# A change to a kernel

A Trainium2 kernel in raw Bass. Each change is traced through the code before it is run; then its result is given, and at the end why.

## The inputs

From the reference program:

~~~python
D_MODEL = 1024
BATCH = 1
SEQ = 256
DEPTH = 2
DEC_BATCH = 8
DEC_SEQ = 8
PAST_LEN = 2048
PAGE_SIZE = 128
N_EVEN = (DEPTH + 1) // 2
N_ODD = DEPTH // 2
NORM_EPS = 1e-6
MLA_HEADS = 8
MLA_NOPE = 64
MLA_ROPE = 32
MLA_V = 64
MLA_Q_RANK = 384
MLA_KV_RANK = 256
MLA_LAT = MLA_KV_RANK + MLA_ROPE
MLA_SCALE = (MLA_NOPE + MLA_ROPE) ** -0.5
ROPE_THETA = 10000.0
Q_BLOCK = 128
RWKV_HEADS = 8
RWKV_HEAD = 64
RWKV_DIM = RWKV_HEADS * RWKV_HEAD
RWKV_W_LORA = 64
RWKV_A_LORA = 64
RWKV_G_LORA = 128
RWKV_PROJ = 3 * RWKV_DIM + RWKV_W_LORA + RWKV_A_LORA + RWKV_G_LORA
RWKV_SPLITS = [RWKV_DIM, 2 * RWKV_DIM, 3 * RWKV_DIM, 3 * RWKV_DIM + RWKV_W_LORA, 3 * RWKV_DIM + RWKV_W_LORA + RWKV_A_LORA]
RWKV_LN_EPS = 64e-5
EVEN_IN = MLA_Q_RANK + MLA_LAT + RWKV_PROJ
EVEN_MIX = MLA_HEADS * MLA_V + RWKV_DIM
GLA_HEADS = 4
GLA_DK = 128
GLA_DV = 256
GLA_KDIM = GLA_HEADS * GLA_DK
GLA_VDIM = GLA_HEADS * GLA_DV
GLA_GATE_RANK = 16
GLA_GATE_NORM = 16.0
GLA_CHUNK = 64
D_FF = 2816
~~~

The reference program's inputs, by name, type and shape:

~~~text
x_prompt: float32 [1, 256, 1024]
x_sample: float32 [8, 8, 1024]
cache_mla: float32 [1, 160, 128, 288]
state_rwkv: float32 [1, 8, 8, 64, 64]
state_rwkv_shift: float32 [1, 8, 1792]
state_gla: float32 [1, 8, 4, 128, 256]
page_table: int32 [8, 16]
norm_mix_even: float32 [1, 1024]
norm_ffn_even: float32 [1, 1024]
w_in_even: float32 [1, 1024, 2464]
mla_q_norm: float32 [1, 384]
mla_kv_norm: float32 [1, 256]
mla_w_uq: float32 [1, 384, 768]
mla_w_uk: float32 [1, 256, 8, 64]
mla_w_uv: float32 [1, 256, 8, 64]
rwkv_mu: float32 [1, 1792]
rwkv_w0: float32 [1, 512]
rwkv_w2: float32 [1, 64, 512]
rwkv_a0: float32 [1, 512]
rwkv_a2: float32 [1, 64, 512]
rwkv_g2: float32 [1, 128, 512]
rwkv_k_k: float32 [1, 8, 64]
rwkv_k_a: float32 [1, 8, 64]
rwkv_r_k: float32 [1, 8, 64]
rwkv_ln_g: float32 [1, 8, 64]
rwkv_ln_b: float32 [1, 8, 64]
w_out_even: float32 [1, 1024, 1024]
ffn_w_gu_even: float32 [1, 1024, 5632]
ffn_w_down_even: float32 [1, 2816, 1024]
norm_mix_odd: float32 [1, 1024]
norm_ffn_odd: float32 [1, 1024]
w_in_odd: float32 [1, 1024, 3088]
gla_a2: float32 [1, 16, 512]
gla_ab: float32 [1, 512]
gla_norm: float32 [1, 4, 256]
w_out_odd: float32 [1, 1024, 1024]
moe_router: float32 [1, 1024, 8]
moe_w_gu: float32 [1, 8, 1024, 7168]
moe_w_down: float32 [1, 8, 3584, 1024]
final_norm: float32 [1024]
~~~

## The kernel

This version passes the check below. Parts that the changes do not touch are left out, as marked.

~~~python
from contextlib import ExitStack
import numpy as np
import concourse.bass as bass
from concourse import mybir
F32 = mybir.dt.float32
F32R = mybir.dt.float32r
I32 = mybir.dt.int32
ALU = mybir.AluOpType
ACT = mybir.ActivationFunctionType
AX_X = mybir.AxisListType.X
P = 128
D = 1024
DC = D // P
SEQ, NB, DS = 256, 8, 8
TOK = SEQ + NB * DS
TILES = [(0, P), (P, P), (2 * P, NB * DS)]
PAST, PAGE = 2048, 128
NPAGE = PAST // PAGE
H = 8
NOPE, ROPE, VD = 64, 32, 64
# ... lines 21 to 32 left out
DFF, DFE = 2816, 3584
NE = 8
# ... lines 35 to 101 left out
    cols, at, parts = {}, 0, []
# ... lines 103 to 110 left out
        self.sem, self.n = sem, 0
def done(eng, ins, sig):
    ins.then_inc(sig.sem, 1)
# ... lines 114 to 116 left out
def model(nc, A, O):
# ... lines 118 to 120 left out
    def sem(name):
        names[0] += 1
        layer_sems.append(nc.alloc_semaphore(f"{name}_{names[0]}"))
        return layer_sems[-1]
# ... lines 125 to 129 left out
    def sbuf(scope, name, shape, dt=F32):
        names[0] += 1
        return scope.enter_context(nc.sbuf_tensor(f"{name}_{names[0]}", shape, dt))
    with ctx:
        CC, _ = constants()
        consts = sbuf(ctx, "consts", [P, sum(n for _, n in CC.values())])
        def C(name, rows=P, lo=0, hi=None):
            at, n = CC[name]
            return consts[0:rows, at + lo:at + (n if hi is None else hi)]
        vecs = sbuf(ctx, "vecs", [P, NVEC])
        def V(name, k=0, n=1):
            return vecs[:, VEC[name][0] + k:VEC[name][0] + k + n]
# ... lines 142 to 172 stand in the diff
            at += n
        assert at <= 768
        r_l9, r_rank, r_mask, r_top = (r_[n].rearrange("p (i e) -> p i e", i=3) for n in (0, 3, 4, 5))
        r_lg = r_l9[:, :, 0:NE]
        r_cmp, r_eq = (r_[n].rearrange("p (i e f) -> p i e f", i=3, e=NE) for n in (1, 2))
        r_cnt, r_over, r_order = r_[6:9]
# ... lines 179 to 183 left out
        ps = [ctx.enter_context(nc.psum_tensor(f"bank{b}", [P, 512], F32)) for b in range(8)]
        dve_order, act_order, pool_order, stored = (Signal(ctx.enter_context(nc.semaphore(x))) for x in (
            "dve_order", "act_order", "pool_order", "stored"))
        def dv(v, ins):
            done(v, ins, dve_order)
# ... lines 189 to 192 left out
        def store(eng, dst, src):
            eng.dma_start(dst, src).then_inc(stored.sem, 16)
            stored.n += 16
        def load(eng, dst, src, sig):
            eng.dma_start(dst, src).then_inc(sig.sem, 16)
            sig.n += 16
        class Linear:
# ... lines 200 to 203 left out
            def pe(self, pe, weights, chunks, rhs, ready=None, rows=None):
                nb = len(self.banks)
                for t in range(self.tiles):
                    if ready:
                        ready(t)
                    if t >= nb:
                        pe.wait_ge(self.act if t % 2 == 0 else self.dve, (t - nb) // 2 + 1)
# ... lines 211 to 225 left out
        def rms_steps(name, src, chunks, gain, dst, width, eps=EPS, bank=7, scratch=None):
# ... lines 227 to 251 left out
        def projection(name, w_dram, pieces, outs, src, norm=None):
            NS, NSP, NBK = 4, 3, 8
            with ExitStack() as st:
# ... lines 255 to 262 left out
                before = [sum(o[4] == outs[n][4] for o in outs[:n]) for n in range(len(outs))]
# ... lines 264 to 274 left out
                with nc.Block() as block:
# ... lines 276 to 294 left out
                    def _(v):
                        if norm:
                            norm[0](v)
                        for i in range(len(pieces)):
                            if i < 2:
                                part = slice(DC // 2 * i, DC // 2 * (i + 1))
# ... lines 301 to 327 left out
        with ExitStack() as ev:
# ... lines 329 to 332 left out
            with ExitStack() as ml:
# ... lines 334 to 343 left out
                with ExitStack() as st:
                    NS, NSP, NBK = 4, 3, 6
# ... lines 346 to 371 left out
                    with nc.Block() as block:
                        @block.sync
                        def _(sp):
                            w = A["w_in_even"][0].rearrange("(c p) n -> p c n", p=P)
                            def load_piece(i):
                                at, n = pieces[i]
                                if i >= NS:
                                    sp.wait_ge(split, i - NS + 1)
                                sp.dma_start(piece_view(ring, i % NS, i), w[:, :, at:at + n]).then_inc(landed[i % NS], 16)
# ... lines 381 to 400 left out
                        def _(t):
                            t.wait_ge(ident_in, 16)
                            for g in range(6):
                                i, half = g // 2, g % 2
# ... lines 405 to 441 left out
                        def _(s):
# ... lines 443 to 447 left out
                            for g in range(0, 6, 2):
                                s.wait_ge(turned, g + 1)
                                i, half = g // 2, g % 2
# ... lines 451 to 478 left out
                        def _(v):
                            for g in range(1, 6, 2):
                                v.wait_ge(turned, g + 1)
                                i, half = g // 2, g % 2
# ... lines 483 to 1009 left out
            with ExitStack() as rk:
# ... lines 1011 to 1286 left out
                with ExitStack() as st:
                    NCH = SEQ // RC
                    YB = (4, 7)
                    ST = sbuf(st, "ST", [P, NCH + 1, 4, RD])
# ... lines 1291 to 1297 left out
                    SN = S0T
# ... lines 1299 to 1396 left out
                            def y_add(c):
                                h0 = 64 * ((c + 1) % 2)
                                v.wait_ge(y_copied, c + 1)
                                v.tensor_tensor(yv[h0:h0 + 64, :, c * RC:(c + 1) * RC], yv[h0:h0 + 64, :, c * RC:(c + 1) * RC],
                                                ps[YB[(c + 1) % 2]][h0:h0 + 64, 0:256].rearrange("p (c t) -> p c t", c=4), ALU.add).then_inc(y_ready, 1)
# ... lines 1402 to 1466 left out
        with ExitStack() as od:
            FC, GU, KG, HALF = DFF // P, DFF // 256, DC // 2, 2048
# ... lines 1469 to 1498 left out
            with ExitStack() as st:
# ... lines 1500 to 1551 left out
                with nc.Block() as block:
# ... lines 1553 to 1582 left out
                    def _(t):
# ... lines 1584 to 1611 left out
                        for i in range(GU0, DN0):
                            g, half = divmod(i - GU0, 2)
# ... lines 1614 to 1631 left out
                        for i in range(DN0, ODD0):
                            half, k0, n = dn[i - DN0]
# ... lines 1634 to 1647 left out
                        for n, (piece, at, width, tile, _) in enumerate(outs):
# ... lines 1649 to 1680 left out
                            bank = ps[4 + n % 4]
# ... lines 1682 to 1705 left out
                    def _(s):
# ... lines 1707 to 1772 left out
                        for k in range(0, DC, 2):
                            s.wait_ge(*taken(len(outs) - DC + k + 1))
                            ins = s.activation(gS[:, k:k + 2, :], gS[:, k:k + 2, :], ACT.Silu)
# ... lines 1776 to 1780 left out
                    def _(v):
# ... lines 1782 to 1834 left out
                        for i in range(3, PIECES):
# ... lines 1836 to 1874 left out
                            if gated:
# ... lines 1876 to 1879 left out
                                for j in range(2):
                                    n = 2 * g + j
                                    v.wait_ge(hhi_ready, n + 1)
                                    v.tensor_tensor(hlo[:, n, :], hT[:, 6 + j, :], hhi[:, n, :].bitcast(F32), ALU.subtract).then_inc(hid_ready, 1)
# ... lines 1884 to 1931 left out
                            if i == ODD0 + 9:
                                for q, (lo, r) in enumerate(TILES):
                                    v.wait_ge(at_full, q + 1)
                                    m = C("gla_T", r, 0, r) if q < 2 else C("sm_T", r, P, P + r)
                                    v.tensor_tensor(AT[0:r, q, :, 0:r], ps[q][0:r, :].rearrange("p (h t) -> p h t", h=GH)[:, :, 0:r],
                                                    m.rearrange("p (o t) -> p o t", o=1).to_broadcast([r, GH, r]), ALU.mult).then_inc(at_free, 1)
                        for wave in range(1, 4):
                            chain(wave)
# ... lines 1940 to 1967 stand in the diff
                whi = sbuf(st, "out_w_hi", [P, NSP, DC * P], F32R)
                wlo = sbuf(st, "out_w_lo", [P, NSP, DC * P], F32R)
# ... lines 1970 to 1992 left out
                def part(buf, n):
# ... lines 1994 to 1996 left out
                def turned(n):
                    i, g = parts[n]
                    if i < 2:
                        return ps[T_BANK[n]][:, :].rearrange("p (c t) -> p c t", c=4)
                    return ps[T_BANK[n]][:, 256 * g:256 * (g + 1)].rearrange("p (d e t) -> p d e t", d=2, e=2)
# ... lines 2002 to 2004 left out
                with nc.Block() as block:
                    @block.sync
                    def _(sp):
                        w_out = A["w_out_odd"][0].rearrange("(c p) n -> p c n", p=P)
                        for i in range(DC):
# ... lines 2010 to 2012 left out
                            if i == NS - 1:
                                sp.dma_start(wr, A["moe_router"][0].rearrange("(c p) e -> p c e", p=P)).then_inc(wr_in, 16)
                                store(sp, O["new_gla_prompt"][0, 0].rearrange("h k v -> k h v"), last_S.rearrange("p (h v) -> p h v", h=GH))
                        for m in range(4):
                            sp.wait_ge(us_taken, 2 * m + 2)
# ... lines 2018 to 2053 stand in the diff
                            m, hp = divmod(s_, 2)
                            t.wait_ge(em_ready, m + 1)
                            if s_ == 0:
                                t.wait_ge(os_act, 4)
                                t.wait_ge(os_dve, 4)
                            else:
                                t.wait_ge(us_taken, s_)
# ... lines 2061 to 2125 left out
                        t.wait_ge(acc_ready, 1)
                        for i, (lo, r) in enumerate(TILES):
                            mm = t.matmul(ps[LB[i]][0:r, NE:NE + 1], acc[:, lo:lo + r], C("ones")[:, 0:1], start=True, stop=True)
# ... lines 2129 to 2139 stand in the diff
                            for q in range(4):
                                mm = t.transpose(ps[RB[n]][0:r, q * P:(q + 1) * P], xg[:, 4 * (n % 2) + q, lo:lo + r], C("ident"))
                            mm.then_inc(rh_full, 1)
# ... lines 2143 to 2155 left out
                            rows(n)
                        t.sem_inc(used, NSM)
# ... lines 2158 to 2237 stand in the diff
                        def split_hi(i):
                            if i >= NSP:
# ... lines 2240 to 2245 left out
                        def mask_rows(m):
                            s.activation(rowEm[:, m, :], rowE[0:64, 2, :], ACT.Copy, scale=C("msel", 64, m, m + 1)).then_inc(em_ready, 1)
                        def gained(m):
# ... lines 2249 to 2257 stand in the diff
                                last = s.activation(oS[i][:, h * DV:(h + 1) * DV], ps[2 * i + h // 2][:, (h % 2) * DV:(h % 2 + 1) * DV], ACT.Square,
                                                    accum_out=ssq[:, 4 * i + h:4 * i + h + 1])
                        ac(s, last)
                        s.activation(root[:, 0:8], ssq[:, 0:8], ACT.Sqrt, bias=C("eps"), scale=1.0 / DV).then_inc(root_ready, 1)
                        s.wait_ge(rr_ready, 1)
                        for i in range(2):
                            for h in range(2):
                                s.activation(oS[i][:, h * DV:(h + 1) * DV], ps[2 * i][:, h * DV:(h + 1) * DV], ACT.Copy,
                                             scale=root[:, 4 * i + h:4 * i + h + 1]).then_inc(os_act, 1)
# ... lines 2267 to 2270 left out
                        s.activation(root[:, 8:10], ssq[:, 8:10], ACT.Sqrt, bias=C("eps"), scale=1.0 / DV).then_inc(root_ready, 1)
                        split_hi(0)
                        s.wait_ge(rr_ready, 2)
                        for hp in range(2):
                            s.activation(oS[2][:, hp * DV:(hp + 1) * DV], ps[4][:, hp * DV:(hp + 1) * DV], ACT.Copy,
                                         scale=root[:, 8 + hp:9 + hp]).then_inc(os_act, 1)
# ... lines 2277 to 2289 left out
                        s.activation(r_rms, r_l9[:, :, NE], ACT.Sqrt, bias=C("eps"), scale=1.0 / D).then_inc(rt_ready, 1)
                        s.wait_ge(rms_ready, 1)
                        for n in range(0, 6, 2):
                            s.wait_ge(rh_full, n + 1)
                            r = TILES[n // 2][1]
                            s.activation(row[0:r, n // 2, 0:512], ps[RB[n]][0:r, :], ACT.Copy, scale=r_rms[0:r, n // 2:n // 2 + 1]).then_inc(rh_act, 1)
                        s.wait_ge(ex_in, 1)
                        for i, (lo, r) in enumerate(TILES):
# ... lines 2298 to 2337 stand in the diff
                            v.wait_ge(hi_ready, i + 1)
                            v.tensor_tensor(wlo[:, i % NSP, :], ring2[:, i % NS, :], whi[:, i % NSP, :].bitcast(F32), ALU.subtract).then_inc(split, 1)
                        def mix(n):
                            v.wait_ge(t_full, min(n + 1, 5))
                            v.tensor_tensor(part(mixT, n), turned(n), part(gS, n), ALU.mult).then_inc(mix_ready, 1)
# ... lines 2343 to 2373 left out
                        for m in range(DC):
# ... lines 2375 to 2385 left out
                            v.tensor_tensor(xT[:, m, :], xT[:, m, :], ps[4 + m % 3][:, 0:TOK], ALU.add).then_inc(x_added, 1)
# ... lines 2387 to 2410 left out
                        dv(v, last)
                        v.tensor_tensor(gate[:, :, 0:NE], r_lg, r_top[:, :, 0:1].to_broadcast([P, 3, NE]), ALU.subtract)
# ... lines 2413 to 2418 stand in the diff
                            v.tensor_scalar(row[0:r, i, 512:D], ps[RB[n]][0:r, :], r_rms[0:r, i:i + 1], None, ALU.mult).then_inc(rh_dve, 1)
                        row_out(1)
                        v.wait_ge(sl_full, 1)
                        for rows, tiles in ((P, slice(0, 2)), (64, slice(2, 3))):
                            dv(v, v.scalar_tensor_tensor(out=slotno[0:rows, tiles, 0:NE], in0=ps[1][0:rows, NE * tiles.start:NE * tiles.stop].rearrange("p (i e) -> p i e", e=NE),
                                                         scalar=-FAR, in1=r_mask[0:rows, tiles, :], op0=ALU.add, op1=ALU.mult))
                            dv(v, v.tensor_scalar(slotno[0:rows, tiles, 0:NE], slotno[0:rows, tiles, 0:NE], FAR, None, ALU.add))
                        for i, (lo, r) in enumerate(TILES):
                            last = v.tensor_scalar(m_sel[0:r, i, :], C("slots", r), slotno[0:r, i, 0:1], 1.0, ALU.is_equal, ALU.mult)
                        last.then_inc(sel_ready, 1)
# ... lines 2429 to 2440 stand in the diff
                                              C("jobno").rearrange("p (j c) -> p j c", j=8), ALU.is_equal))
                        dv(v, v.tensor_tensor(r_tmp, r_OH, C("expert").rearrange("p (o c) -> p o c", o=1).to_broadcast([P, 8, 24]), ALU.mult))
# ... lines 2443 to 2445 left out
                        v.sem_inc(jobs_ready, 1)
                        v.wait_ge(ex_out, 1)
                        for i, (lo, r) in enumerate(TILES):
                            dv(v, v.tensor_scalar(r_top[0:r, i, 1:2], r_top[0:r, i, 1:2], 1.0, None, ALU.add))
# ... lines 2450 to 2458 stand in the diff
                                last = v.tensor_copy(r_g24[0:r, q * NE:(q + 1) * NE], gate[0:r, i, 0:NE])
                            dv(v, last)
# ... lines 2461 to 2463 left out
                            v.tensor_scalar(slotno[0:r, i, NE:16], r_red[0:r, :], FAR, None, ALU.add)
                            dv(v, v.tensor_tensor(r_tmp[0:r, :, :], r_OH[0:r, :, :], r_g24[0:r, :].rearrange("p (o c) -> p o c", o=1).to_broadcast([r, 8, 24]), ALU.mult))
# ... lines 2466 to 2504 stand in the diff
            sq = sbuf(st, "sq", [P, DC, TOK])
            yrow = sbuf(st, "yrow", [P, 3, D])
            n_dve, n_pe, n_act = rms_steps("fin", xT[:, :, :], DC, V("final_norm", 0, 8), hT, D, scratch=sq)
            h_ready, full, f_act, f_dve = (sem(x) for x in ("fin_h", "yrow_full", "yrow_act", "yrow_dve"))
            with nc.Block() as block:
                @block.tensor
                def _(t):
                    n_pe(t)
                    t.wait_ge(h_ready, 1)
# ... lines 2514 to 2528 left out
                def _(v):
                    n_dve(v)
                    v.sem_inc(h_ready, 1)
# ... lines 2532 to 2546 left out
def kernel(**inputs):
# ... lines 2548 to 2550 left out
    arrays, A, O = {}, {}, {}
    for name, a in list(inputs.items()) + [("consts", constants()[1])]:
        a = np.ascontiguousarray(a)
        arrays[f"in_{name}"] = a
        A[name] = nc.dram_tensor(f"in_{name}", a.shape, mybir.dt.from_np(a.dtype), kind="ExternalInput").ap()
    for name, shape in _OUTS:
        O[name] = nc.dram_tensor(f"out_{name}", shape, F32, kind="ExternalOutput").ap()
# ... lines 2558 to 2560 left out
~~~

## The check

Each version is built for the chip and then run in the instruction-level simulator with its race detector on. The run must end, and the outputs must be finite and agree with the reference within bounds. A version can fail by a data race, a semaphore race, a deadlock, NaN or inf, wrong values, a read of memory that it has not written, or a refusal by the build. The simulator fills memory that was never written with NaN and refuses most reads of bytes that still belong to an earlier tile.

## Change 1, to the kernel above

~~~diff
--- before.py
+++ after.py
@@ -142,31 +142,29 @@
         xT = sbuf(ctx, "xT", [P, DC, TOK])
         rstd = sbuf(ctx, "rstd", [P, TOK])
         M_SLOT, NSM, M_EARLY = 2048, 14, 3
-        CAP, CA, CB = 96, 64, 32
+        CAP, SG, SL = 96, 3, 32
         GW, NG, GP = 1024, 4, 8
         FT = DFE // P
         FIRST_DN = 28
         M_PIECES = FIRST_DN + FT // 2
-        TURN_SEL, GATHER = FIRST_DN + 4, {FIRST_DN + 7: 0, FIRST_DN + 9: 1}
+        STATIC = NE - 1
         assert M_PIECES % NSM == 0
         with ExitStack() as mo:
             row = sbuf(mo, "rowH", [P, 3, D])
-            sil = sbuf(mo, "sil", [P, 768])
-            selg = sbuf(mo, "selg", [P, 3, 2 * P])
-            selT = sbuf(mo, "selT", [P, 2, TOK])
-            gslot = sbuf(mo, "gate_of_slot", [P, 2])
-            gjunk = sbuf(mo, "gate_rows", [P, 2, TOK])
-            gap = sbuf(mo, "gap", [P, 3072 - 768 - 6 * P - 4 * TOK - 2])
+            sil = sbuf(mo, "sil", [P, SG, 256])
+            selg = sbuf(mo, "selg", [P, 3, SG, P])
+            selT = sbuf(mo, "selT", [P, SG, TOK])
+            gap = sbuf(mo, "gap", [P, 3072 - SG * 256 - 9 * P - SG * TOK])
             m_ring = sbuf(mo, "ring", [P, NSM, M_SLOT])
             slotno = sbuf(mo, "slotno", [P, 3, MAXJOB])
             gate = sbuf(mo, "gate", [P, 3, MAXJOB])
             jobs = sbuf(mo, "jobs", [1, MAXJOB], I32)
             njobs = sbuf(mo, "njobs", [1, 8], I32)
             m_sel = sbuf(mo, "sel", [P, 3, CAP])
-            m_x = sbuf(mo, "x", [P, DC, CAP])
+            m_x = sbuf(mo, "x", [P, SG, DC, SL])
             hrow = sbuf(mo, "hrow", [P, 768])
-            m_h = sbuf(mo, "hid", [P, FT, CAP])
-            Y = sbuf(mo, "Y", [P, 768])
+            m_h = sbuf(mo, "hid", [P, SG, FT, SL])
+            Y = sbuf(mo, "Y", [P, SG, 256])
         at, r_ = 0, []
         for n in (3 * NE + 3, 192, 192, 3 * NE, 3 * NE, 3 * 8, NE, 24, 24, 24, 24, 8, 4):
             r_.append(hrow[:, at:at + n])
@@ -1940,28 +1938,31 @@
                             odd_take(G0 + wave)
             m_landed = [sem(f"moe_landed{n}") for n in range(NSM)]
             used, jobs_ready = sem("pieces_used"), sem("jobs_ready")
-            (sel_ready, selg_ready, xg_full, x_ready, st_full, gs_ready, st_ready, sil_ready, h_ready, ht_full, hid_ready, y_ready, yo_full, yo_added) = (
-                sem(f"moe_{x}") for x in ("sel_ready", "selg_ready", "gathered", "x_ready", "sel_turned", "gate_ready", "selT_ready", "silu_ready",
-                                          "hidden_ready", "hidden_turned", "hid_ready", "y_ready", "scattered", "y_added"))
+            (sel_ready, selg_ready, xg_full, x_ready, st_full, st_ready, sil_ready, h_ready, hid_ready, y_ready, yo_full, yo_added) = (
+                sem(f"moe_{x}") for x in ("sel_ready", "selg_ready", "gathered", "x_ready", "sel_turned", "selT_ready", "silu_ready",
+                                          "hidden_ready", "hid_ready", "y_ready", "scattered", "y_added"))
             def load_piece(sp, gu, dn, i):
                 s_ = i % NSM
                 if i < FIRST_DN:
                     g, a, k0, nk, w = piece_of(i)
                     src = gu[:, k0:k0 + nk, a, g * GW:g * GW + w]
                 else:
-                    c, nk = 2 * (i - FIRST_DN), 2
-                    src = dn[:, c:c + 2, :]
+                    g, b, nk = (i - FIRST_DN) // 4, 2 * ((i - FIRST_DN) % 4), 2
+                    src = dn[g * GW:g * GW + 4 * quarter(g), :].rearrange("(p b) n -> p b n", p=P)[:, b:b + 2, :]
                 sp.dma_start(m_ring[:, s_, :].rearrange("p (c n) -> p c n", c=nk), src).then_inc(m_landed[s_], 16)
+            def expert_weights(e):
+                if isinstance(e, int):
+                    return A["moe_w_gu"][0, e].rearrange("(p c) (a n) -> p c a n", p=P, a=2), A["moe_w_down"][0, e]
+                return (A["moe_w_gu"][0, bass.ds(e, 1)].rearrange("e (p c) (a n) -> p (e c) a n", p=P, a=2),
+                        A["moe_w_down"][0, bass.ds(e, 1)].rearrange("e f n -> (e f) n"))
             def piece_of(i):
                 if i < 24:
                     return i // GP, i % GP // 4, 2 * (i % 4), 2, GW
                 return 3, (i - 24) // 2, 4 * (i % 2), 4, DFE - 3 * GW
-            def wide(g):
-                return GW // 2 if g < 3 else (DFE - 3 * GW) // 2
-            def halves(g):
-                n = wide(g) // P
-                hid = slice(GP * g, GP * g + 2 * n)
-                return ((4, n, 2, hid, slice(0, CA)), (5, n // 2, 4, hid, slice(CA, CAP)))
+            def quarter(g):
+                return GW // 4 if g < 3 else (DFE - 3 * GW) // 4
+            def column(j, base):
+                return slice(j + base, j + base + 1) if isinstance(j, int) else bass.ds(j + base, 1)
             with ExitStack() as st:
                 NS, NSP = 4, 3
                 ring2 = sbuf(st, "out_ring", [P, NS, DC * P])
@@ -2018,36 +2019,24 @@
                             for b in (m, 4 + m):
                                 store(sp, O["new_gla_sample"][0, b].rearrange("h k v -> k h v"), Ss[:, b, :, :])
                         sp.wait_ge(mix_ready, 6)
-                        gu = A["moe_w_gu"][0, 0].rearrange("(c p) (a n) -> p c a n", p=P, a=2)
+                        gu, dn = expert_weights(0)
                         for i in range(M_EARLY):
-                            load_piece(sp, gu, None, i)
+                            load_piece(sp, gu, dn, i)
                         sp.wait_ge(stored.sem, stored_all)
-                        gu = A["moe_w_gu"][0, 0].rearrange("(c p) (a n) -> p c a n", p=P, a=2)
                         sp.wait_ge(rh_full, 6)
                         for i in range(M_EARLY, NSM):
-                            load_piece(sp, gu, None, i)
+                            load_piece(sp, gu, dn, i)
+                        def load_job(e, j, base, first_piece):
+                            gu, dn = expert_weights(e)
+                            for i in range(first_piece, M_PIECES):
+                                sp.wait_ge(used, M_PIECES * j + (M_PIECES * base + i + 1))
+                                load_piece(sp, gu, dn, i)
+                        for j in range(STATIC):
+                            load_job(j, j, 0, NSM if j == 0 else 0)
                         sp.wait_ge(jobs_ready, 1)
-                        last_job = sp.value_load(njobs[0:1, 1:2], min_val=NE - 1, max_val=NE + 5)
-                        def weights(j):
-                            e = sp.value_load(jobs[0:1, j], min_val=0, max_val=NE - 1)
-                            gu = A["moe_w_gu"][0, bass.ds(e, 1)].rearrange("e (c p) (a n) -> p (e c) a n", p=P, a=2)
-                            dn = A["moe_w_down"][0, bass.ds(e, 1)].rearrange("e (c p) n -> p (e c) n", p=P)
-                            return gu, dn
-                        def rest_of(j, gu, dn):
-                            first = sp.snap(M_PIECES * j + 1)
-                            for i in range(NSM, M_PIECES):
-                                sp.wait_ge(used, first + i)
-                                load_piece(sp, gu, dn, i)
-                            return first
-                        with sp.Fori(0, last_job) as j:
-                            gu, dn = weights(bass.ds(j, 1))
-                            first = rest_of(j, gu, dn)
-                            gu, dn = weights(bass.ds(j + 1, 1))
-                            for i in range(NSM):
-                                sp.wait_ge(used, first + (M_PIECES + i))
-                                load_piece(sp, gu, dn, i)
-                        gu, dn = weights(bass.ds(last_job, 1))
-                        rest_of(last_job, gu, dn)
+                        rest = sp.value_load(njobs[0:1, 0:1], min_val=1, max_val=7)
+                        with sp.Fori(0, rest) as j:
+                            load_job(sp.value_load(jobs[0:1, bass.ds(j + STATIC, 1)], min_val=0, max_val=NE - 1), j, STATIC, 0)
                     @block.tensor
                     def _(t):
                         def update(s_):
@@ -2129,11 +2118,11 @@
                         mm.then_inc(ss_full, 1)
                         t.wait_ge(x_added, DC)
                         t.wait_ge(us_taken, 8)
-                        def gather(half):
-                            for c in range(4):
-                                for i, (lo, r) in enumerate(TILES):
-                                    mm = t.matmul(ps[2 + half][:, c * CAP:(c + 1) * CAP], row[0:r, i, (4 * half + c) * P:(4 * half + c + 1) * P],
-                                                  m_sel[0:r, i, :], start=(i == 0), stop=(i == 2))
+                        def gather(s_):
+                            for i, (lo, r) in enumerate(TILES):
+                                for y in range(4):
+                                    mm = t.matmul(ps[3 + s_][SL * y:SL * y + SL, 0:256], m_sel[0:r, i, SL * s_:SL * s_ + SL], row[0:r, i, 256 * y:256 * (y + 1)],
+                                                  start=(i == 0), stop=(i == 2), tile_position=(0, SL * y))
                             mm.then_inc(xg_full, 1)
                         def rows(n):
                             lo, r = TILES[n // 2]
@@ -2158,80 +2147,86 @@
                         t.wait_ge(rh_act, 3)
                         t.wait_ge(rh_dve, 3)
                         t.wait_ge(sel_ready, 1)
-                        gather(0)
-                        gather(1)
-                        t.wait_ge(jobs_ready, 1)
-                        n = t.value_load(njobs[0:1, 0:1], min_val=NE, max_val=NE + 6)
+                        for s_ in range(SG):
+                            gather(s_)
+                        SB, DB = [6, 7, 3, 4], [6, 7, 2]
                         def scatter(z):
-                            for x in range(2):
-                                for y in range(2):
-                                    b, half = 2 * y + x, slice(CA * y, CA * y + CA)
-                                    at = (z + 2 * x) * P
-                                    t.matmul(ps[4 + b][:, 0:TOK], Y[half, at:at + P], selT[half, 0, :], start=True, stop=False, tile_position=(CA * y, 0))
-                            for b in range(4):
-                                quarter = slice(CB * b, CB * b + CB)
-                                mm = t.matmul(ps[4 + b][:, 0:TOK], Y[quarter, 512 + z * P:512 + (z + 1) * P], selT[quarter, 1, :], start=False, stop=True, tile_position=(CB * b, 0))
+                            for s_ in range(SG):
+                                for y in range(4):
+                                    part = slice(SL * y, SL * y + SL)
+                                    mm = t.matmul(ps[SB[y]][:, 0:TOK], Y[part, s_, z * P:(z + 1) * P], selT[part, s_, :], start=(s_ == 0), stop=(s_ == SG - 1), tile_position=(SL * y, 0))
                             mm.then_inc(yo_full, 1)
-                        def products(bank_a, bank_b, act, s_, k0, nk, w, start, stop):
-                            for bank, m, at, n_ in ((bank_a, CA, 0, w // 2), (bank_b, CB, CA, w // 4)):
-                                for q in range(nk):
-                                    for y in range(P // m):
-                                        mm = t.matmul(ps[bank][m * y:m * y + m, 0:n_], act[:, k0 + q, at:at + m], m_ring[:, s_, q * w + y * n_:q * w + (y + 1) * n_],
-                                                      start=(start and q == 0), stop=(stop and q == nk - 1), tile_position=(0, m * y))
-                            return mm
-                        with t.Fori(0, n) as j:
-                            def landed_piece(i):
-                                t.wait_ge(m_landed[i % NSM], 16 * (M_PIECES // NSM) * j + 16 * (i // NSM + 1))
-                            def turned(g):
-                                if g == 0:
-                                    t.wait_ge(yo_added, 2 * j + 2)
-                                else:
-                                    t.wait_ge(hid_ready, NG * j + g)
-                                t.wait_ge(h_ready, NG * j + (g + 1))
-                                for bank, nb, _, _, _ in halves(g):
-                                    for q in range(nb):
-                                        at = (0 if bank == 4 else 512) + q * P
-                                        mm = t.transpose(ps[bank][:, q * P:(q + 1) * P], hrow[:, at:at + P], C("ident"))
-                                mm.then_inc(ht_full, 1)
-                            t.wait_ge(st_ready, j + 1)
+                        def job(j, base):
+                            def count(per, c):
+                                return per * j + (per * base + c)
+                            def first(a, g, k, s_):
+                                if a == 0 and g == 0 and k == 0:
+                                    t.wait_ge(x_ready, count(SG, s_ + 1))
+                                    if s_ == 2 and not (isinstance(j, int) and j == 0):
+                                        t.wait_ge(y_ready, count(SG, -2))
+                            def products(act, banks, k, s_, slot, at, w, start, stop, before=None):
+                                for g3 in range(SG):
+                                    if before:
+                                        before(g3)
+                                    for y in range(4):
+                                        mm = t.matmul(ps[banks[g3]][SL * y:SL * y + SL, 0:w], act[:, g3, k, :], m_ring[:, slot, at + y * w:at + (y + 1) * w],
+                                                      start=start, stop=stop, tile_position=(0, SL * y))
+                                return mm
+                            again = not (isinstance(j, int) and j == 0)
                             for i in range(FIRST_DN):
                                 g, a, k0, nk, w = piece_of(i)
-                                landed_piece(i)
-                                if i in (0, 2):
-                                    t.wait_ge(x_ready, 2 * j + (1 + i // 2))
+                                t.wait_ge(m_landed[i % NSM], count(48, 16 * (i // NSM + 1)))
                                 if g >= 1 and k0 == 0:
-                                    t.wait_ge(sil_ready if a == 0 else h_ready, NG * j + g)
-                                products(a, 2 + a, m_x, i % NSM, k0, nk, w, k0 == 0, k0 + nk == DC).then_inc(used, 1)
-                                if i in (1, 3):
-                                    if i == 1:
-                                        t.wait_ge(y_ready, j + 1)
+                                    t.wait_ge(sil_ready if a == 0 else h_ready, count(NG, g))
+                                if i == 4 and again:
+                                    t.wait_ge(yo_added, count(2, 0))
+                                for q in range(nk):
+                                    k = k0 + q
+                                    mm = products(m_x, [3 * a, 3 * a + 1, 3 * a + 2], k, 0, i % NSM, q * w, quarter(g), k == 0, k == DC - 1,
+                                                  before=(lambda s_: first(a, g, k, s_)))
+                                mm.then_inc(used, 1)
+                                if i < 2 and again:
+                                    if i == 0:
+                                        t.wait_ge(y_ready, count(SG, 0))
+                                        t.wait_ge(st_ready, count(SG, 0))
                                     else:
-                                        t.wait_ge(yo_added, 2 * j + 1)
-                                    scatter(i // 2)
-                                if i % GP == 2 and g >= 1:
-                                    turned(g - 1)
+                                        t.wait_ge(yo_added, count(2, -1))
+                                    scatter(i)
+                            t.wait_ge(sil_ready, count(NG, NG))
                             for d in range(FT // 2):
                                 i = FIRST_DN + d
-                                landed_piece(i)
-                                t.wait_ge(hid_ready, NG * j + ((2 * d + 1) // GP + 1))
-                                products(6, 7, m_h, i % NSM, 2 * d, 2, D, d == 0, d == FT // 2 - 1).then_inc(used, 1)
-                                if d == 2:
-                                    turned(NG - 1)
-                                if i == TURN_SEL:
-                                    t.wait_ge(selg_ready, j + 1)
-                                    for x in range(2):
-                                        for tile in range(3):
-                                            lo, r = TILES[tile]
-                                            mm = t.transpose(ps[x][:, lo:lo + r], selg[0:r, tile, x * P:(x + 1) * P], C("ident", r, 0, r))
+                                t.wait_ge(m_landed[i % NSM], count(48, 16 * (i // NSM + 1)))
+                                if 2 * d % GP == 0:
+                                    t.wait_ge(hid_ready, count(NG, 2 * d // GP + 1))
+                                for q in range(2):
+                                    mm = products(m_h, DB, 2 * d + q, 0, i % NSM, q * D, D // 4, d == 0 and q == 0, d == FT // 2 - 1 and q == 1)
+                                mm.then_inc(used, 1)
+                                if d in (2, 3, 5):
+                                    s_ = (2, 3, 5).index(d)
+                                    if s_ == 0:
+                                        t.wait_ge(selg_ready, count(1, 1))
+                                    if s_ == 2:
+                                        t.wait_ge(st_ready, count(SG, 1))
+                                    for n, (lo, r) in enumerate(TILES):
+                                        mm = t.transpose(ps[s_ % 2][:, lo:lo + r], selg[0:r, n, s_, :], C("ident", r, 0, r))
                                     mm.then_inc(st_full, 1)
-                                if i in GATHER:
-                                    t.wait_ge(sel_ready, j + 2)
-                                    gather(GATHER[i])
-                        t.wait_ge(st_ready, t.snap(n + 1))
-                        t.wait_ge(y_ready, t.snap(n + 1))
+                                if d in (7, 8, 9):
+                                    if d == 7:
+                                        t.wait_ge(h_ready, count(NG, NG))
+                                        t.wait_ge(sel_ready, count(1, 2))
+                                    gather(d - 7)
+                        for j in range(STATIC):
+                            job(j, 0)
+                        t.wait_ge(jobs_ready, 1)
+                        rest = t.value_load(njobs[0:1, 0:1], min_val=1, max_val=7)
+                        with t.Fori(0, rest) as j:
+                            job(j, STATIC)
+                        t.wait_ge(y_ready, t.snap(SG * rest + SG * STATIC))
+                        t.wait_ge(st_ready, t.snap(SG * rest + SG * STATIC))
+                        t.wait_ge(x_ready, t.snap(SG * rest + SG * (STATIC + 1)))
                         for z in range(2):
                             if z:
-                                t.wait_ge(yo_added, t.snap(2 * n + 1))
+                                t.wait_ge(yo_added, t.snap(2 * rest + (2 * STATIC - 1)))
                             scatter(z)
                     @block.scalar
                     def _(s):
@@ -2249,9 +2244,6 @@
                             s.wait_ge(x_added, m + 1)
                             s.activation(xg[:, m, :], xT[:, m, :], ACT.Copy, scale=V("norm_ffn_odd", m)).then_inc(xg_ready, 1)
                             s.activation(sq[:, m, :], xT[:, m, :], ACT.Square).then_inc(x_sq, 1)
-                        def gather_out(half, value):
-                            s.wait_ge(xg_full, value)
-                            s.activation(m_x[:, 4 * half:4 * half + 4, :], ps[2 + half][:, 0:4 * CAP].rearrange("p (q t) -> p q t", q=4), ACT.Copy).then_inc(x_ready, 1)
                         for i in range(2):
                             s.wait_ge(o_full, i + 1)
                             for h in range(GH):
@@ -2298,40 +2290,28 @@
                             s.activation(gate[0:r, i, 0:NE], gate[0:r, i, 0:NE], ACT.Exp, scale=r_rms[0:r, i:i + 1])
                             ins = s.activation(r_top[0:r, i, 1:2], r_top[0:r, i, 1:2], ACT.Exp, scale=r_rms[0:r, i:i + 1])
                         ins.then_inc(ex_out, 1)
-                        gather_out(0, 1)
-                        gather_out(1, 2)
+                        def silu_job(j, base):
+                            def count(per, c):
+                                return per * j + (per * base + c)
+                            for g, last_piece in enumerate((3, 11, 19, 25)):
+                                s.wait_ge(used, count(M_PIECES, NSM + last_piece + 1))
+                                if g or not (isinstance(j, int) and j == 0):
+                                    s.wait_ge(h_ready, count(NG, g))
+                                for s_ in range(SG):
+                                    ins = s.activation(sil[:, s_, 0:quarter(g)], ps[s_][:, 0:quarter(g)], ACT.Silu)
+                                ins.then_inc(sil_ready, 1)
+                            for s_ in range(SG):
+                                s.wait_ge(st_full, count(SG, s_ + 1))
+                                s.activation(selT[:, s_, :], ps[s_ % 2][:, 0:TOK], ACT.Copy).then_inc(st_ready, 1)
+                            s.wait_ge(used, count(M_PIECES, NSM + M_PIECES))
+                            for bank, s_ in ((2, 2), (6, 0), (7, 1)):
+                                s.activation(Y[:, s_, :], ps[bank][:, 0:256], ACT.Copy).then_inc(y_ready, 1)
+                        for j in range(STATIC):
+                            silu_job(j, 0)
                         s.wait_ge(jobs_ready, 1)
-                        n = s.value_load(njobs[0:1, 0:1], min_val=NE, max_val=NE + 6)
-                        with s.Fori(0, n) as j:
-                            def silu(g, last_piece):
-                                s.wait_ge(used, M_PIECES * j + (NSM + last_piece + 1))
-                                if g:
-                                    s.wait_ge(h_ready, NG * j + g)
-                                wa = wide(g)
-                                s.activation(sil[:, 0:wa], ps[0][:, 0:wa], ACT.Silu)
-                                s.activation(sil[:, 512:512 + wa // 2], ps[2][:, 0:wa // 2], ACT.Silu).then_inc(sil_ready, 1)
-                            def hid_out(g):
-                                s.wait_ge(ht_full, NG * j + (g + 1))
-                                for bank, nb, y, hid, slots in halves(g):
-                                    ins = s.activation(m_h[:, hid, slots].rearrange("p (y q) t -> p q y t", y=y), ps[bank][:, 0:nb * P].rearrange("p (q y t) -> p q y t", q=nb, y=y), ACT.Copy)
-                                ins.then_inc(hid_ready, 1)
-                            silu(0, 3)
-                            hid_out(0)
-                            silu(1, 11)
-                            hid_out(1)
-                            silu(2, 19)
-                            silu(3, 25)
-                            hid_out(2)
-                            hid_out(3)
-                            s.wait_ge(st_full, j + 1)
-                            for x in range(2):
-                                s.activation(gjunk[:, x, :], ps[x][:, 0:TOK], ACT.Copy, accum_out=gslot[:, x:x + 1]).then_inc(gs_ready, 1)
-                            for half in range(2):
-                                gather_out(half, 2 * j + (3 + half))
-                            s.wait_ge(used, M_PIECES * j + (NSM + M_PIECES))
-                            s.wait_ge(gs_ready, 2 * j + 2)
-                            s.activation(Y[:, 0:512], ps[6][:, :], ACT.Copy, scale=gslot[:, 0:1])
-                            s.activation(Y[:, 512:768], ps[7][:, 0:256], ACT.Copy, scale=gslot[:, 1:2]).then_inc(y_ready, 1)
+                        rest = s.value_load(njobs[0:1, 0:1], min_val=1, max_val=7)
+                        with s.Fori(0, rest) as j:
+                            silu_job(j, STATIC)
                     @block.vector
                     def _(v):
                         def split_lo(i):
@@ -2413,6 +2393,9 @@
                         dv(v, v.tensor_tensor(r_top[:, :, 1:2], r_top[:, :, 1:2], r_top[:, :, 0:1], ALU.subtract))
                         v.sem_inc(ex_in, 1)
                         v.wait_ge(rms_ready, 1)
+                        def x_turn(s_, value):
+                            v.wait_ge(xg_full, value)
+                            v.transpose(m_x[:, s_, :, :], ps[3 + s_][:, 0:256].rearrange("p (r k) -> p k r", k=DC)).then_inc(x_ready, 1)
                         def row_out(n):
                             v.wait_ge(rh_full, n + 1)
                             i, r = n // 2, TILES[n // 2][1]
@@ -2429,12 +2412,13 @@
                         row_out(3)
                         row_out(5)
                         dv(v, v.tensor_copy(r_cnt, ps[1][:, 3 * NE:4 * NE]))
+                        for s_ in range(SG):
+                            x_turn(s_, s_ + 1)
                         for q in range(3):
                             last = v.tensor_tensor(r_over[:, q * NE:(q + 1) * NE], r_cnt, C("part")[:, q * NE:(q + 1) * NE], ALU.is_gt)
                         dv(v, last)
                         dv(v, v.tensor_tensor_scan(r_order, C("ones", P, 0, 24), r_over, 0.0, ALU.mult, ALU.add))
-                        v.tensor_scalar(njobs[0:1, 1:2], r_order[0:1, 23:24], float(NE - 1), None, ALU.add)
-                        dv(v, v.tensor_scalar(njobs[0:1, 0:1], r_order[0:1, 23:24], float(NE), None, ALU.add))
+                        dv(v, v.tensor_scalar(njobs[0:1, 0:1], r_order[0:1, 23:24], float(NE - STATIC), None, ALU.add))
                         dv(v, v.tensor_tensor(r_order, r_order, r_over, ALU.mult))
                         dv(v, v.tensor_scalar(r_order, r_order, 1.0, None, ALU.subtract))
                         dv(v, v.tensor_tensor(r_OH, r_order.rearrange("p (o c) -> p o c", o=1).to_broadcast([P, 8, 24]),
@@ -2450,9 +2434,6 @@
                             dv(v, v.reciprocal(r_top[0:r, i, 2:3], r_top[0:r, i, 1:2]))
                             dv(v, v.scalar_tensor_tensor(out=gate[0:r, i, 0:NE], in0=gate[0:r, i, 0:NE], scalar=r_top[0:r, i, 2:3], in1=r_mask[0:r, i, :],
                                                          op0=ALU.mult, op1=ALU.mult))
-                        n = v.value_load(njobs[0:1, 0:1], min_val=NE, max_val=NE + 6)
-                        v.memset(Y[:, :], 0.0).then_inc(y_ready, 1)
-                        v.memset(selT[:, :, :], 0.0).then_inc(st_ready, 1)
                         for i, (lo, r) in enumerate(TILES):
                             for q in range(3):
                                 v.tensor_tensor(r_s24[0:r, q * NE:(q + 1) * NE], slotno[0:r, i, 0:NE], C("part", r)[:, q * NE:(q + 1) * NE], ALU.subtract)
@@ -2466,39 +2447,49 @@
                             dv(v, v.tensor_reduce(gate[0:r, i, NE:16], r_tmp[0:r, :, :], AX_X, ALU.add))
                         def y_add(z, value):
                             v.wait_ge(yo_full, value)
-                            for b in range(4):
-                                last = v.tensor_tensor(xT[:, z + 2 * b, :], xT[:, z + 2 * b, :], ps[4 + b][:, 0:TOK], ALU.add)
+                            for y, bank in enumerate((6, 7, 3, 4)):
+                                last = v.tensor_tensor(xT[:, 2 * y + z, :], xT[:, 2 * y + z, :], ps[bank][:, 0:TOK], ALU.add)
                             last.then_inc(yo_added, 1)
-                        with v.Fori(0, n) as j:
+                        def hidden_job(j, base):
+                            def count(per, c):
+                                return per * j + (per * base + c)
                             def hidden(g, last_piece):
-                                wa = wide(g)
-                                v.wait_ge(used, M_PIECES * j + (NSM + last_piece + 1))
-                                v.wait_ge(sil_ready, NG * j + (g + 1))
-                                if g:
-                                    v.wait_ge(ht_full, NG * j + g)
-                                v.tensor_tensor(hrow[:, 0:wa], sil[:, 0:wa], ps[1][:, 0:wa], ALU.mult)
-                                v.tensor_tensor(hrow[:, 512:512 + wa // 2], sil[:, 512:512 + wa // 2], ps[3][:, 0:wa // 2], ALU.mult).then_inc(h_ready, 1)
-                            for z in range(2):
-                                y_add(z, 2 * j + (z + 1))
+                                n = quarter(g)
+                                v.wait_ge(used, count(M_PIECES, NSM + last_piece + 1))
+                                v.wait_ge(sil_ready, count(NG, g + 1))
+                                if g or not (isinstance(j, int) and j == 0):
+                                    v.wait_ge(hid_ready, count(NG, g))
+                                for s_ in range(SG):
+                                    ins = v.tensor_tensor(hrow[:, 256 * s_:256 * s_ + n], sil[:, s_, 0:n], ps[3 + s_][:, 0:n], ALU.mult)
+                                ins.then_inc(h_ready, 1)
+                                v.wait_ge(h_ready, count(NG, g + 1))
+                                for s_ in range(SG):
+                                    ins = v.transpose(m_h[:, s_, GP * g:GP * g + n // SL, :], hrow[:, 256 * s_:256 * s_ + n].rearrange("p (r b) -> p b r", r=SL))
+                                ins.then_inc(hid_ready, 1)
+                            if not (isinstance(j, int) and j == 0):
+                                for z in range(2):
+                                    y_add(z, count(2, z - 1))
                             hidden(0, 7)
                             hidden(1, 15)
                             for k, (lo, r) in enumerate(TILES):
-                                for x, (m, at) in enumerate(((CA, 0), (CB, CA))):
-                                    last = v.tensor_scalar(selg[0:r, k, x * P:(x + 1) * P].rearrange("p (y t) -> p y t", t=m),
-                                                           C("slots", r, at, at + m).rearrange("p (o t) -> p o t", o=1).to_broadcast([r, P // m, m]),
-                                                           slotno[0:r, k, bass.ds(j, 1)], gate[0:r, k, bass.ds(j, 1)], ALU.is_equal, ALU.mult)
+                                last = v.tensor_scalar(selg[0:r, k, :, :].rearrange("p s (y t) -> p s y t", t=SL),
+                                                       C("slots", r).rearrange("p (s o t) -> p s o t", o=1, t=SL).to_broadcast([r, SG, 4, SL]),
+                                                       slotno[0:r, k, column(j, base)], gate[0:r, k, column(j, base)], ALU.is_equal, ALU.mult)
                             last.then_inc(selg_ready, 1)
                             for k, (lo, r) in enumerate(TILES):
-                                last = v.tensor_scalar(m_sel[0:r, k, :], C("slots", r), slotno[0:r, k, bass.ds(j + 1, 1)], 1.0, ALU.is_equal, ALU.mult)
+                                last = v.tensor_scalar(m_sel[0:r, k, :], C("slots", r), slotno[0:r, k, column(j, base + 1)], 1.0, ALU.is_equal, ALU.mult)
                             last.then_inc(sel_ready, 1)
                             hidden(2, 23)
                             hidden(3, 27)
-                            for x in range(2):
-                                v.wait_ge(gs_ready, 2 * j + (x + 1))
-                                last = v.tensor_scalar(selT[:, x, :], ps[x][:, 0:TOK], 0.0, None, ALU.is_gt)
-                            last.then_inc(st_ready, 1)
+                            for s_ in range(SG):
+                                x_turn(s_, count(SG, SG + s_ + 1))
+                        for j in range(STATIC):
+                            hidden_job(j, 0)
+                        rest = v.value_load(njobs[0:1, 0:1], min_val=1, max_val=7)
+                        with v.Fori(0, rest) as j:
+                            hidden_job(j, STATIC)
                         for z in range(2):
-                            y_add(z, v.snap(2 * n + (z + 1)))
+                            y_add(z, v.snap(2 * rest + (2 * STATIC - 1 + z)))
         mixers.close()
         with ExitStack() as st:
             hT = sbuf(st, "hT", [P, DC, TOK])
~~~

### Trace

1. Hunks in order.
   - Allocations: `sil`, `selg`, `selT`, `m_x`, `m_h` and `Y` are split by `SG=3` groups of `SL=32` slots. `gslot` and `gjunk` go; `STATIC=7`.
   - Semaphores: `gs_ready` and `ht_full` go. `load_piece` and `expert_weights` use a (p c) or (p b) row order; `quarter` and `column` are new.
   - SP: seven unrolled jobs, then a Fori over `rest`.
   - PE: `gather` to banks 3, 4, 5; `scatter` to 6, 7, 3, 4; gate products to 0, 1, 2; up products to 3, 4, 5; down products to 6, 7, 2; selector transposes to 0, 1, 0.
   - ACT: `silu_job` does silu, selT copies and Y copies.
   - DVE: `x_turn`, `hidden_job` with its own transposes, `y_add`, one njobs value.

2. Space. The old block through `gap` is 3072 floats. The new one is 768 + 1152 + 960 + 192 = 3072. `m_x` stays 768, `m_h` 2688, `Y` 768. There is no growth.

3. Does the layout agree? Gather puts slot t, feature 256y+c, at partition 32y+t. `x_turn` reads "p (r k) -> p k r" with r=32, k=8, so `m_x[32y+r, s, k, t]` is feature 8(32y+r)+k. The weights are "(p c)" with c=8, which is the same number. Hidden unit 256y+8r+b lands at `m_h[32y+r, s, 8g+b, t]`, matching "(p b)". For g=3, quarter is 128, b runs to 4, and down pieces 12 and 13 take rows 3072 to 3583 with b=0 and 2. Output chunk 2y+z matches `xT[:, 2*y + z, :]`. The values agree.

4. Do the gates still apply? `selg` carries the gate and its transpose is copied to selT unchanged, so Y needs no scale. The removed `gs_ready` waits have no remaining user.

5. Piece counts. M_PIECES = 28 + 14 = 42, three rounds of 14 slots, and `count(48, ...)` is 16·3 per job. SP waits `used` at 42j+i+1. With the initial `sem_inc(used,NSM)`, that means piece 42j+i-14 is consumed. Job 0 begins at piece 14. In the Fori, base 7 gives 294 more. This closes.

6. yo counters. Job 1 scatters as yo_full 1 and 2; `y_add(z, count(2, z-1))` waits 1 and 2. PE waits yo_added 1 before scatter(1) and 2 at i=4. The tail waits 2·rest+13 and 2·rest+14. With rest=1 there are 8 jobs and 16 increments: 15, then 16. It closes.

7. DVE same-engine hazards. hrow is written and signals h_ready. `v.wait_ge(h_ready, count(NG, g + 1))` precedes the transpose, and the next overwrite waits `hid_ready`. The Trainium skill's vector page says the DRAIN does not cover a read-after-write; the wait does. m_h for the next job is written after `used` shows its piece 7, past all the previous down products.

8. Operands of scatter. Each K=32 row tile y writes its own bank, SB[y], so different row tiles do not share a bank. Y is written behind `used` of the whole job, and PE waits y_ready 3j and st_ready 3j before reading Y and selT. Columns for the last selection: j+8 with j at most 6 gives 14, inside 0 to 15.

9. Banks 3, 4, 5. Up products of g wait `h_ready`; the first ones at i=4 come after the x_ready waits, and after yo_added for 3 and 4. Gather at d=7 waits h_ready 4(j+1). Scatter at i=0 follows all three x_ready waits. Ordered.

10. Banks 6, 7, 2. Down products at d=0 come after the i=4 wait for yo_added and after `t.wait_ge(sil_ready, count(NG, NG))`. Next job's gate product into bank 2 waits y_ready 3j-2, the first Y copy, which reads bank 2. Scatter into 6 and 7 waits y_ready 3j. Ordered.

11. Banks 0 and 1. In job 0, PE transposes s_=0 into bank 0, s_=1 into bank 1 and s_=2 into bank 0. The last waits st_ready 1, so only ACT's first copy is known finished. ACT then reads bank 1 (st_ready 2) and bank 0 again (st_ready 3) through `s.activation(selT[:, s_, :], ps[s_ % 2][:, 0:TOK], ACT.Copy)`. What holds job 1's first gate product from bank 0?

12. At job 1, i=0, k=0, g3=0, `first` waits only `x_ready` 4, then a start=True matmul writes bank 0. g3=1 waits x_ready 5 and writes bank 1. `t.wait_ge(st_ready, count(SG, 0))`, value 3, stands after all of piece 0's products. The old code had `t.wait_ge(st_ready, j + 1)` before the first piece.

13. Could another chain order them?
   - x_ready 4 comes from DVE after xg_full 4 and hidden(3). xg_full comes from PE itself; hidden(3) waits sil_ready 4, which ACT raised before the selT copies.
   - hid_ready and h_ready are DVE's. selg_ready and sel_ready are DVE's.
   - m_landed comes from SP, which waits only `used`, raised by PE.
   - y_ready 1 would follow the selT copies on ACT's queue, but PE waits it only at g3=2, after banks 0 and 1 have been written.

   No path leads from ACT's second and third copies to those writes. In usual timing ACT finishes long before, since about eight down pieces lie between, but nothing makes it so. A slow ACT would read product data in place of the selector, or collide in the bank.

14. Remaining places. At job 0, i=0, bank 1 was last read by DVE for `r_cnt`, ahead of `x_turn`; the last readers of banks 0 and 2 lie partly in omitted lines. selg is rewritten behind `used` of piece 15. The final scatter waits for y_ready, st_ready and x_ready totals 3(rest+7), 3(rest+7) and 3(rest+8), which match. No circular wait appears: selT copies need st_full, and s_=2 needs only the first copy.

15. Weighing. Layout, counters and space hold. The one fault is the unordered ACT read of banks 1 and 0 against PE's first gate products of every job after the first. The missing order exists on every schedule, although the values would usually be right. A detector that tracks ordering should report it at job 1. The forecast is a data race; the remaining chance of passing lies in the wide time gap.

Verdict before the run: it fails with a data race (chance of passing: 14 in 100).

### Result

The version failed with a data race.

~~~text
PsumBankConflict: PSUM bank conflict (core 0): PE WRITE(bank0) and the earlier Activation READ(bank0) both use PSUM bank 0, partitions 0-31, and nothing orders them: the earlier instruction is Activation instruction #426 and engine PE is only synchronized with Activation instructions through #424.
Prior Instruction I-21681 : ACT Activation wait:S[moe_sel_turned_321]>=3 out=[dt.float32@selT_8_set+640:[[960, 128], [1, 320]]] in=[dt.float32@bank0_set:[[512, 128], [1, 320]], 0, 1, 0] func=ActivationFunctionType.Copy  update:S[moe_selT_ready_322]++1
Current Instruction I-12794 :  PE Matmult wait:S[moe_x_ready_320]>=4 out=[dt.float32@bank0_set:[[512, 32], [1, 256]]] in=[dt.float32@ring_10_set:[[28672, 128], [1, 256]], dt.float32@x_16_set:[[768, 128], [1, 32]]] start_tensor_calc=True stop_tensor_calc=False tile_size=(128, 32) tile_position=(0, 0) 
~~~

## Trying a fix

Steps 11 and 12 found it. Activation #426 is the third selT copy, `selT_8_set+640` from bank0; #424 is the first, reached by `st_ready` 1. PE's `x_ready` 4 write is job 1's first product. `first` must wait for `st_ready` 3j, covering banks 0 and 1.

~~~diff
--- before.py
+++ after.py
@@ -2163,4 +2163,6 @@
                                 if a == 0 and g == 0 and k == 0:
                                     t.wait_ge(x_ready, count(SG, s_ + 1))
+                                    if s_ == 0 and not (isinstance(j, int) and j == 0):
+                                        t.wait_ge(st_ready, count(SG, 0))
                                     if s_ == 2 and not (isinstance(j, int) and j == 0):
                                         t.wait_ge(y_ready, count(SG, -2))
@@ -2189,5 +2191,4 @@
                                     if i == 0:
                                         t.wait_ge(y_ready, count(SG, 0))
-                                        t.wait_ge(st_ready, count(SG, 0))
                                     else:
                                         t.wait_ge(yo_added, count(2, -1))
~~~

The moved wait sees all three selT copies of the previous job before banks 0 and 1 are overwritten, and still precedes `scatter(0)`. PE has already raised the three `st_full` counts those copies need, so no cycle forms. Counts and space stay as they were. Bank 2 keeps its `y_ready` wait, and the printed orders of banks 3 to 7 close. A fault in a later job or in the loop could still have been hidden. Chance of passing: 84 in 100.

The patched version passed the check.

The pass confirms that the missing wait was the fault and that the checked run holds no second one; the patched version was not run on a chip. The patch cures the fault. PE's first product can no longer start beside ACT's last selector copies, but that overlap was the race. A wait for `st_ready` 3(j+1) at the end of `job`, after the down pieces, would also order it. Removing the later wait was not tested alone.

## Why change 1 failed

The rule comes from the message and the Trainium skill's PSUM page: two engines on one bank and quadrant need an order. Before the change, `t.wait_ge(st_ready, j + 1)` stood ahead of the first piece and gave it. The page says overlap raises `PSUM_COLLISION`, with wrong data mostly read. The order is missing on a chip too, but about eight down pieces separate the accesses, so actual overlap is likely rare; not run.

The trace in hindsight. Steps 11 to 13 decided it. The result settles the doubt in step 15 whether the wide time gap would hide the fault: the checker goes by ordering. Step 14 left the last readers of banks 0 and 2 before job 0 partly to omitted lines; the pass of the patched version settles that for the check. The same missing order on bank 1, named in steps 11 and 12, is not in the message; the patched version's earlier wait for 3 covers it.

To carry over. When a PSUM bank is reused across loop trips, find the last reader of the previous trip on each engine and check that a wait, on that engine's signal or through another engine that waited for it, orders that read before the first write of the next trip, not merely before the data's later consumer.
